# A change to a kernel

A Trainium2 kernel in raw Bass. Each change is traced through the code before it is run; then its result is given, and at the end why.

## The inputs

From the reference program:

~~~python
D_MODEL = 1024
BATCH = 1
SEQ = 1024
DEPTH = 2
DEC_BATCH = 1
DEC_SEQ = 32
PAST_LEN = 128
CHUNK = 64
N_EVEN = (DEPTH + 1) // 2
N_ODD = DEPTH // 2
PLE_DIM = 256
NORM_EPS = 1e-6
NEG_INF = -1e30
CONV_W = 4
A_WIDTH = D_MODEL // 2
A_BLOCKS = 8
A_BLK = A_WIDTH // A_BLOCKS
RG_C = 8.0
B_HEADS = 8
B_KV_HEADS = 2
B_HEAD_DIM = 64
B_GROUPS = B_HEADS // B_KV_HEADS
B_Q = B_HEADS * B_HEAD_DIM
B_KV = B_KV_HEADS * B_HEAD_DIM
WINDOW = 128
WIN_CHUNKS = WINDOW // CHUNK
L0_IN = 2 * A_WIDTH + B_Q + 2 * B_KV
L0_MIX = A_WIDTH + B_Q
C_WIDTH = D_MODEL
C_HEADS = 4
C_HEAD_DIM = C_WIDTH // C_HEADS
C_QK_BLK = 4
L1_IN = 3 * C_WIDTH + 2 * C_HEADS
D_FF = ((8 * D_MODEL + 3 * 256 - 1) // (3 * 256)) * 256
kernel_name = 'hybrid_streaming_rglru_swa_mlstm_step'
~~~

The reference program's inputs, by name, type and shape:

~~~text
x_prompt: float32 [1, 1024, 1024]
x_sample: float32 [1, 32, 1024]
cache_a_conv: float32 [1, 1, 3, 512]
state_a_h: float32 [1, 1, 512]
cache_b_k: float32 [1, 1, 128, 2, 64]
cache_b_v: float32 [1, 1, 128, 2, 64]
cache_c_conv: float32 [1, 1, 3, 1024]
state_c_C: float32 [1, 1, 4, 256, 256]
state_c_n: float32 [1, 1, 4, 256]
state_c_m: float32 [1, 1, 4]
p_prompt: float32 [2, 1, 1024, 256]
p_sample: float32 [2, 1, 32, 256]
norm_mix_g: float32 [2, 1024]
norm_ffn_g: float32 [2, 1024]
final_g: float32 [1024]
ab_w_in: float32 [1, 1024, 1792]
ab_conv_w: float32 [1, 4, 512]
ab_conv_b: float32 [1, 512]
ab_w_r: float32 [1, 8, 64, 64]
ab_b_r: float32 [1, 512]
ab_w_i: float32 [1, 8, 64, 64]
ab_b_i: float32 [1, 512]
ab_lambda: float32 [1, 512]
ab_sinks: float32 [1, 8]
ab_w_out: float32 [1, 1024, 1024]
c_w_in: float32 [1, 1024, 3080]
c_b_gate: float32 [1, 8]
c_conv_w: float32 [1, 4, 1024]
c_conv_b: float32 [1, 1024]
c_w_q: float32 [1, 256, 4, 4]
c_w_k: float32 [1, 256, 4, 4]
c_norm_g: float32 [1, 1024]
c_w_out: float32 [1, 1024, 1024]
ffn_w_in: float32 [2, 1024, 5632]
ffn_w_out: float32 [2, 2816, 1024]
ple_w_proj: float32 [2, 256, 1024]
ple_w_gate: float32 [2, 1024, 1024]
~~~

## The kernel

This version passes the check below. Parts that the changes do not touch are left out, as marked.

~~~python
from contextlib import ExitStack
import numpy as np
import concourse.bass as bass
from concourse import mybir
F32 = mybir.dt.float32
F32R = mybir.dt.float32r
ALU = mybir.AluOpType
ACT = mybir.ActivationFunctionType
AX = mybir.AxisListType
ds = bass.ds
P = 128
D = 1024
KT = D // P
TP, TS = 1024, 32
TOK = TP + TS
NT = 3
TW = TOK // NT
# ... lines 18 to 20 left out
AT = 4
# ... lines 22 to 28 left out
H = 4
# ... lines 30 to 38 left out
B0_FFN = B0_OUT + B_OUT0
B0_PLE = B0_FFN + B_FFN
B1_GATE = B0_PLE + B_PLE
# ... lines 42 to 45 left out
B1_FFN = B1_OUT + 8
B1_PLE = B1_FFN + B_FFN
NBLK = B1_PLE + B_PLE
NW = 4
NRAW = 2
# ... lines 51 to 57 left out
NVEC = (_at + 7) // 8 * 8
# ... lines 59 to 61 left out
        self.eng, self.sem, self.n = eng, sem, 0
# ... lines 63 to 70 left out
def build(nc, I, O):
    with ExitStack() as ctx:
# ... lines 73 to 75 left out
        def sem(name):
            return ctx.enter_context(nc.semaphore(name))
# ... lines 78 to 84 left out
        raw = at("raw", 0, [P, NRAW, KT * P])
        wh = at("wh", o_wh, [P, NW, KT, P], F32R)
# ... lines 87 to 98 left out
        ybuf = at("ybuf", m, [P, KT, TOK])
# ... lines 100 to 111 left out
        seeds = at("seeds", o_vecs + NVEC + 288, [P, 24])
# ... lines 113 to 144 left out
        cols = at("cols", c + 3712, [P, CH, 4, H])
        decay = at("decay", c + 3856, [P, CH, H])
# ... lines 147 to 150 left out
        vb = at("vb", c + 6580, [P, H, HC + 1])
        ob = at("ob", c + 7608, [P, H, HC])
        cs = at("cs", c + 8632, [P, H, 2, HC + 1])
        kw = at("kw", c + 10688, [P, KT, P])
        dw = at("dw", c + 11712, [P, H, P])
        sw = at("sw", c + 12224, [P, H, P])
        hb = at("hb", c + 12736, [P, H, HC])
# ... lines 158 to 160 left out
        iq = at("iq", m + 14784, [P, H, HC + 1])
# ... lines 162 to 167 left out
        vod = nc.dram_tensor("vod", [CH, P, 2 * D], F32, kind="Internal").ap()
        arowd = nc.dram_tensor("arowd", [H, CH * P], F32, kind="Internal").ap()
        raw_landed = [sem(f"raw_landed{i}") for i in range(NRAW)]
# ... lines 171 to 177 stand in the diff
        acc_free = sem("acc_free")
        init_done = sem("init_done")
        vec_in = sem("vec_in")
# ... lines 181 to 189 left out
        lam_exp = sem("lam_exp")
        sp_ready = sem("sp_ready")
# ... lines 192 to 196 left out
        cconv_sent = sem("cconv_sent")
        m_kept = sem("m_kept")
        m_sent = sem("m_sent")
# ... lines 200 to 205 stand in the diff
        ss_done = sem("ss_done")
        rt_ready = sem("rt_ready")
        rstd_ready = sem("rstd_ready")
        xt_ready = sem("xt_ready")
# ... lines 210 to 221 left out
        y_ready = sem("y_ready")
# ... lines 223 to 225 left out
        fill_free = sem("fill_free")
# ... lines 227 to 301 left out
        def tail_acc(phase, u):
            return DONE0[phase] + sum(tt < NT - 1 for _, tt in TAIL[phase][SKIP[phase]:u + 1])
        def tail_free(phase, u):
# ... lines 305 to 313 stand in the diff
            return DONE0["in0"] + sum(tt < NT - 1 for _, tt in IN0[:u + 1])
        def in0_read(p):
            return FREE0["in0"] + max(u for u, (q, _) in enumerate(IN0) if q == p) + 1
# ... lines 317 to 320 left out
        def q_filled(n):
            last = (q_cols(n)[0] + q_cols(n)[1] - 1) // TW
            return 4 * last
# ... lines 324 to 343 left out
        def hilo(pe, out, whi, wlo, mhi, mlo, first, last):
            pe.matmul(out, whi, mhi, start=first, stop=False)
            pe.matmul(out, whi, mlo, start=False, stop=False)
            return pe.matmul(out, wlo, mhi, start=False, stop=last)
        @block.sync
        def _(sp):
            for p, b in enumerate((0, 1, 2, 3, 4, 5, 10, 11, 12, 13, 6, 7, 8, 9)):
                sp.wait_ge(raw_free, p + 1)
                sp.dma_start(raw[:, p % NRAW, :], I["wstream"][b]).then_inc(raw_landed[p % NRAW], 16)
                if p == 3:
                    sp.dma_start(ua[:, :, 3 + TP:6 + TP], I["a_conv"]).then_inc(m0_in, 16)
                    sp.dma_start(lbd[:, :, :, :], I["lbd"]).then_inc(m0_in, 16)
                    sp.dma_start(ident[:, :], I["ident"]).then_inc(m0_in, 16)
                    sp.dma_start(kt[:, 9 * P:10 * P], I["kc"]).then_inc(m0_in, 16)
                    sp.dma_start(vtok[:, 9, :], I["vc"]).then_inc(m0_in, 16)
            for i in range(B_IN0 // NRAW, NBLK // NRAW):
# ... lines 360 to 365 stand in the diff
            pool.memset(seeds[:, 1:2], 0.0).then_inc(block_done, NW)
            pool.memset(seeds[:, 2:3], 0.0).then_inc(acc_free, 6)
            pool.memset(seeds[:, 3:4], 0.0).then_inc(down_added, DA)
            pool.memset(seeds[:, 4:5], 0.0).then_inc(silu_done, 2)
            for j, s_ in enumerate((rt_ready, rstd_ready, ss_done, xt_ready, xl_ready, cl_ready, num_read, cup_read,
                                    hb_ready, htr_done, ple_added)):
                pool.memset(seeds[:, 8 + j:9 + j], 0.0).then_inc(s_, 1)
            for j in range(2):
                pool.memset(seeds[:, 20 + j:21 + j], 0.0).then_inc(stage_out[j], 16)
            pool.memset(seeds[:, 6:7], 0.0).then_inc(zero_ready, 1)
            zero = seeds[:, 6:7].to_broadcast([P, KT * P])
            pool.wait_ge(zero_ready, 1)
            later = {B0_FFN + 2: XLN["ffn0"] + KT * NT, B1_FFN + 2: XLN["ffn1"] + KT * NT,
                     B1_GATE + 1: XLN["mix1"] + KT * 2, B1_GATE + 2: XLN["mix1"] + KT * NT}
            for b in range(NBLK):
                j, r = b % NW, b % NRAW
                pool.wait_ge(raw_landed[r], 16 * (b // NRAW + 1))
                pool.wait_ge(block_done, b + 1)
# ... lines 384 to 387 left out
                hi = wh[:, j, :, :].rearrange("p k c -> p (k c)")
                lo = wl[:, j, :, :].rearrange("p k c -> p (k c)")
                if b in ACT_HIGH:
                    pool.wait_ge(high_made, ACT_HIGH.index(b) + 1)
                else:
                    pool.tensor_tensor(hi, raw[:, r, :], zero, ALU.add).then_inc(hi_made, 1)
                    pool.wait_ge(hi_made, b + 1 - sum(a < b for a in ACT_HIGH))
                pool.tensor_tensor(lo, raw[:, r, :], hi.bitcast(F32), ALU.subtract).then_inc(raw_free, 1)
        def split_count(b):
            return b + 1 + NRAW
# ... lines 398 to 400 left out
        def _(pe):
# ... lines 402 to 411 left out
            def tail_phase(phase, b0, ni, xl_at=None, last_chunk=None):
                for u, (j, tt) in enumerate(TAIL[phase]):
# ... lines 414 to 420 left out
                    pe.wait_ge(raw_free, split_count(b0 + j))
                    pe.wait_ge(acc_free, tail_free(phase, u) - 6)
# ... lines 423 to 429 left out
                    mm.then_inc(acc_done if tt < NT - 1 else block_done, 1)
# ... lines 431 to 433 left out
            def dense(slot, b, free, bank0, xl_at=None):
                pe.wait_ge(raw_free, split_count(b))
                for tt in range(NT):
                    pe.wait_ge(acc_free, free + tt + 1)
# ... lines 438 to 443 left out
                    mm.then_inc(acc_done if tt < NT - 1 else block_done, 1)
# ... lines 445 to 558 left out
            def ffn(layer, b0):
                xl_at = XLN[f"ffn{layer}"]
                c0 = FCH * layer
                def up(cx, b, slot0, first=False):
                    for f in range(2):
                        pe.wait_ge(raw_free, split_count(b + 2 * f + 1))
                        for tt in range(NT):
                            pair = 6 * cx + 3 * f + tt
                            if first and f == 0:
                                out = f"out{layer}"
                                last = max(u for u in range(18, 24) if tail_bank(out, u) in (2 * tt, 2 * tt + 1))
# ... lines 570 to 681 left out
            for half in range(2):
                for i in range(0, 2):
                    for pr in range(2):
# ... lines 685 to 688 left out
                        for j in range(CH):
# ... lines 690 to 692 left out
                            pe.wait_ge(acc_free, FREE0["vo1"] - 6 + 9 * pair + j + 1)
# ... lines 694 to 701 left out
                            else:
                                mm.then_inc(block_done, 2)
# ... lines 704 to 730 left out
            def chunk(n, last):
# ... lines 732 to 753 left out
                for h in (2, 3):
                    if n != 1:
                        across(h)
# ... lines 757 to 763 stand in the diff
                        pe.wait_ge(cup_read, 1 + 8 * n + u - 3)
                    pe.matmul(bank((0, 1, 4, 5)[u % 4], HC + 1), kw[:, u, :], vb[:, u // 2, :],
                              start=True, stop=True).then_inc(cup_done, 1)
            pe.wait_ge(acc_free, FREE0["vo1"] + 72)
# ... lines 768 to 779 left out
            ffn(1, B1_FFN)
# ... lines 781 to 783 left out
        def _(dve):
            step = Steps(dve, dve_step)
            def rstd_of(ni, tt):
                g = 3 * ni + tt
                dve.wait_ge(rt_ready, 1 + g + 1)
                dve.reciprocal(rstd[:, tt * TW:(tt + 1) * TW], rt[:, :]).then_inc(rstd_ready, 1)
            def low(ni, tt, k):
                sl = slice(tt * TW, (tt + 1) * TW)
# ... lines 792 to 797 left out
            def add_squares(ni, u):
                sums, sqb = tail_sums(ni)
                tt = TAIL[PHASE[ni]][u][1]
                sl = slice(tt * TW, (tt + 1) * TW)
# ... lines 802 to 804 left out
            def final(tt, k):
                sl = slice(tt * TW, (tt + 1) * TW)
                dve.wait_ge(rstd_ready, 1 + 3 * 4 + tt + 1)
                dve.scalar_tensor_tensor(ybuf[:, k, sl], x[:, k, sl], vec("g_fin", k), rstd[:, sl],
                                         ALU.mult, ALU.mult).then_inc(xt_ready, 1)
            def tail_phase(ni, add):
                skip = SKIP[PHASE[ni]]
# ... lines 812 to 821 stand in the diff
                    if ni < 4 and u >= 17:
                        for k in (0, 1):
# ... lines 824 to 834 stand in the diff
                        low(ni, 1, k)
                    for k in range(KT):
                        low(ni, 2, k)
# ... lines 838 to 844 stand in the diff
                        final(2, k)
            def unit_wait(tt, done, b):
                if tt < NT - 1:
                    dve.wait_ge(acc_done, done)
                else:
                    dve.wait_ge(block_done, done_count(b))
            def tail_unit_wait(phase, b0, u):
# ... lines 852 to 854 left out
                else:
                    dve.wait_ge(block_done, done_count(b0 + j))
            def out_phase(phase, b0, ni, layer):
                def add(u):
                    j, tt = TAIL[phase][u]
                    tail_unit_wait(phase, b0, u)
                    xs = x[:, j, tt * TW:(tt + 1) * TW]
                    dve.tensor_tensor(xs, bank(tail_bank(phase, u)), xs, ALU.add).then_inc(acc_free, 1)
# ... lines 863 to 869 left out
            def ffn(layer):
# ... lines 871 to 882 left out
                def hidden(cx, b, par):
                    def scale(v):
# ... lines 885 to 888 left out
                        else:
                            dve.wait_ge(block_done, done_count(b + 2 * f + 1))
# ... lines 891 to 903 left out
                def add(cx, b, rest=None):
                    for u in range(24):
# ... lines 906 to 910 left out
                        if u % 12 == 11:
                            dve.wait_ge(block_done, done_count(b + u // 12))
# ... lines 913 to 917 left out
                b0 = (B0_FFN, B1_FFN)[layer]
# ... lines 919 to 928 left out
            def ple(layer, b0):
# ... lines 930 to 937 left out
                dve.wait_ge(acc_free, free)
                ni = 2 + 2 * layer
                clear_sums(ni)
                def add(u):
# ... lines 942 to 944 left out
                    dve.tensor_tensor(prod[:, u % 2, :], sig[:, u % 2, :], pp[:, j, sl], ALU.mult).then_inc(acc_free, 1)
                    dve.wait_ge(acc_free, free + u + 1)
                    dve.tensor_tensor(x[:, j, sl], prod[:, u % 2, :], x[:, j, sl], ALU.add).then_inc(ple_added, 1)
                tail_phase(ni, add)
            def log1p(z, e, q, p):
                step(dve.tensor_scalar(z, e, 2.0, None, ALU.add))
                step(dve.reciprocal(z, z))
                step(dve.tensor_tensor(z, z, e, ALU.mult))
                step(dve.tensor_tensor(q, z, z, ALU.mult))
                step(dve.tensor_scalar(p, q, 1.0 / 19.0, None, ALU.mult))
                for d in range(17, 1, -2):
                    step(dve.scalar_tensor_tensor(p, p, 1.0 / d, q, ALU.add, ALU.mult))
                step(dve.scalar_tensor_tensor(p, p, 1.0, z, ALU.add, ALU.mult))
# ... lines 958 to 967 left out
            dve.scalar_tensor_tensor(ab, lam, -1.0, lam, ALU.mult, ALU.max).then_inc(lam_abs, 1)
# ... lines 969 to 977 left out
            def in0_out(u):
                p, tt = IN0[u]
                sl = slice(tt * TW, (tt + 1) * TW)
                if tt < NT - 1:
                    dve.wait_ge(acc_done, in0_done(u))
                else:
                    dve.wait_ge(block_done, done_count(B0_IN + p))
# ... lines 985 to 987 left out
                if p < 5:
                    dst, sample, off = (ua[:, p, :], 6 + TP, 3) if p < 4 else (kt[:, :], 10 * P, P)
                    if tt < NT - 1:
                        dve.tensor_tensor(dst[:, off + tt * TW:off + (tt + 1) * TW], src, r, ALU.mult).then_inc(acc_free, 1)
# ... lines 992 to 997 left out
                    dve.tensor_tensor(dst[:, sample:sample + TS], src[:, LAST:TW], r[:, LAST:TW], ALU.mult).then_inc(acc_free, 1)
                else:
                    dst = vt[:, sl] if p == 5 else ga[:, p - 6, sl] if p < 10 else qt0[:, p - 10, sl]
                    dve.tensor_tensor(dst, src, r, ALU.mult).then_inc(acc_free, 1)
# ... lines 1002 to 1004 left out
            for k in range(KT):
                low(0, 0, k)
# ... lines 1007 to 1012 stand in the diff
            outs(2, 3)
            for k in range(KT):
                low(0, 2, k)
            rstd_of(0, 1)
            input_sum(2)
            outs(4, 5, 6, 7)
            rstd_of(0, 2)
            dve.wait_ge(init_done, 2 + AT + 4)
            dve.wait_ge(m0_in, 16 * 5)
            outs(8)
            def conv(t):
                dve.wait_ge(acc_free, in0_read(t))
# ... lines 1025 to 1031 left out
                        step(ins)
                    else:
                        ins.then_inc(uc_ready, 1)
# ... lines 1035 to 1046 stand in the diff
                l1, l3 = lr1[t % 2], lr3[t % 2]
                dve.tensor_tensor(l3[:, :], l3[:, :], uc[t % 2][:, :], ALU.mult).then_inc(iu_done, 1)
                if t < AT - 1:
# ... lines 1050 to 1065 left out
            dve.wait_ge(h_ready, AT)
            outs(27)
            for t in range(AT):
# ... lines 1069 to 1072 left out
                dve.tensor_tensor(ga[:, t, TP:TOK], ua[:, t, SA:CA], ga[:, t, TP:TOK], ALU.mult).then_inc(y_ready, 1)
            step.wait()
            dve.wait_ge(y_ready, AT)
# ... lines 1076 to 1121 left out
            def y_low(tt):
                sl = slice(tt * TW, (tt + 1) * TW)
                dve.wait_ge(yh_ready, tt + 1)
                dve.tensor_tensor(xl[:, 0:4, sl], ga[:, :, sl], xh[:, 0:4, sl].bitcast(F32),
                                  ALU.subtract).then_inc(mix_low, 1)
# ... lines 1127 to 1130 left out
            def fill_add(f):
                j, tt = TAIL["out0"][f - 8]
                dve.wait_ge(fill_done, 4 + f - 8 + 1)
                if f == 8:
                    dve.wait_ge(x_in, 16)
                xs = x[:, j, tt * TW:(tt + 1) * TW]
                dve.tensor_tensor(xs, bank(7), xs, ALU.add).then_inc(fill_free, 1)
            def fill_out(f):
                j, tt = f % 4, 1 + f // 4
                sl = slice(tt * TW, (tt + 1) * TW)
                if tt < NT - 1:
                    dve.wait_ge(fill_done, f + 1)
                else:
                    dve.wait_ge(block_done, done_count(B0_IN + 10 + j))
                dve.tensor_tensor(qt0[:, j, sl], bank(7), rstd[:, sl], ALU.mult).then_inc(fill_free, 1)
# ... lines 1146 to 1148 left out
            for h in range(2 * NQ):
                if h % 2 == 0 and h // 2 - 1 in LOW_O:
# ... lines 1151 to 1155 left out
                for f in FILL.get(h - 1, ()):
                    if f < 8:
                        fill_out(f)
# ... lines 1159 to 1171 stand in the diff
            ffn(0)
            ple(0, B0_PLE)
            dve.wait_ge(x_saved, 16)
# ... lines 1175 to 1180 left out
            for tt in range(NT):
                unit_wait(tt, DONE0["g1"] + tt + 1, B1_GATE)
                sl = slice(tt * TW, (tt + 1) * TW)
                dve.wait_ge(rstd_ready, 1 + 3 * 2 + tt + 1)
                dve.tensor_tensor(gtmp[0:36, :], ps[0:36, (OFF["g1"] + tt) % 6, 0:TW], rstd[0:36, sl],
                                  ALU.mult).then_inc(acc_free, 1)
                dve.wait_ge(acc_free, FREE0["g1"] + tt + 1)
# ... lines 1188 to 1193 left out
            dve.wait_ge(acc_free, FREE0["g1"] + 3)
            dve.scalar_tensor_tensor(R[2], R[1], -1.0, R[1], ALU.mult, ALU.max).then_inc(fabs_ready, 1)
            dve.wait_ge(fexp_ready, 1)
            log1p(R[3], R[2], R[4], R[5])
# ... lines 1198 to 1219 left out
            dve.wait_ge(acc_free, FREE0["u1"] + 24)
# ... lines 1221 to 1283 left out
            def normalise(h):
                dve.tensor_scalar(hb[:, h, :], hb[:, h, :], st[:, 24 + 2 * h:25 + 2 * h], st[:, 44 + h:45 + h],
                                  ALU.subtract, ALU.mult).then_inc(hb_ready, 1)
# ... lines 1287 to 1289 left out
            def chunk(n, last, nxt):
# ... lines 1291 to 1299 left out
                numerator(1)
                if last is not None:
                    normalised(last)
# ... lines 1303 to 1313 stand in the diff
                                       cols[:, ds(TAKEN[n], 1), 2, :].rearrange("p a h -> p (a h)"), ALU.max))
                step(dve.reciprocal(st[:, 36:40], st[:, 32:36]))
                for u in range(4):
# ... lines 1317 to 1319 left out
                for h in range(H):
                    step.mark(dve.scalar_tensor_tensor(hb[:, h, :], iq[:, h, 0:HC], st[:, 36 + h:37 + h],
                                                       ob[:, h, :], ALU.mult, ALU.mult))
                if nxt is None:
                    for u in range(4, 8):
                        update(n, u)
                else:
                    update(n, 4)
                    update(n, 5)
                    if last is not None:
                        out_low(last)
# ... lines 1331 to 1333 left out
                for h in range(H):
                    step.mark(dve.bn_stats(st[:, 6 * h:6 * h + 6], hb[:, h, :]))
                step.wait()
                if nxt is not None:
                    decays(nxt)
                for h in range(H):
                    dve.bn_aggr(st[:, 24 + 2 * h:26 + 2 * h], st[:, 6 * h:6 * h + 6]).then_inc(var_ready, 1)
                if nxt is not None:
                    weigh(nxt)
                elif last is not None:
                    out_low(last)
# ... lines 1345 to 1353 left out
            for h in range(H):
                normalise(h)
# ... lines 1356 to 1361 left out
        def _(act):
            def squares(tt):
                act.wait_ge(xt_in[tt], 16)
                act.wait_ge(ss_done, 1 + tt)
                sl = slice(tt * TW, (tt + 1) * TW)
                for k in range(KT):
                    act.activation(sqx[:, (KT * tt + k) % 12, :], x[:, k, sl], ACT.Square).then_inc(sq_ready, 1)
            def root(ni, tt):
                g = 3 * ni + tt
                act.wait_ge(ss_done, 1 + g + 1)
                act.wait_ge(rstd_ready, 1 + g)
                act.activation(rt[:, :], bank(6 + tt % 2), ACT.Sqrt, bias=vec("eps"), scale=1.0 / D).then_inc(rt_ready, 1)
            def high(ni, tt, k):
                gname = ("g_mix0", "g_ffn0", "g_mix1", "g_ffn1")[ni]
                sl = slice(tt * TW, (tt + 1) * TW)
                act.activation(xh[:, k, sl], x[:, k, sl], ACT.Copy, scale=vec(gname, k)).then_inc(xh_ready, 1)
            def input_squares(tt):
                sl = slice(tt * TW, (tt + 1) * TW)
                for k in range(KT):
                    n = KT * tt + k
# ... lines 1382 to 1395 stand in the diff
                for k in range(KT):
                    high(0, 2, k)
                root(0, 1)
                input_squares(2)
                root(0, 2)
                act.dma_start(dist[:, :, :], I["dist"]).then_inc(dist_in, 16)
            def square(ni, u, sem, count):
                j, tt = TAIL[PHASE[ni]][u]
                sqb = tail_sums(ni)[1]
                act.wait_ge(sem, count)
# ... lines 1406 to 1416 stand in the diff
                if ni < 4:
                    if u >= 16:
                        for k in (0, 1):
                            high(ni, (u - 16) // 4, 2 * ((u - 16) % 4) + k)
                    if ni != 2 and u in (19, 23):
                        root(ni, (u - 19) // 4)
                    if u == 23:
                        for k in range(KT):
                            high(ni, 2, k)
# ... lines 1426 to 1440 stand in the diff
                        square(ni, u, fill_free, 8 + u + 1)
                    else:
                        square(ni, u, acc_free, tail_free(phase, u))
                    if u in (7, 8):
                        kk = u - 7
                        act.wait_ge(p_in, 16 * (layer + 1))
                        act.activation(ph[:, kk, :], praw[:, kk, :], ACT.Copy).then_inc(ph_ready, 1)
                    tail_norm(ni, u)
            def ffn(layer):
                c0 = FCH * layer
                def hidden(cx, b, par, outs):
                    if outs:
                        act.wait_ge(down_added, DA + 24 * (cx - 1))
                    def high(v):
                        f, tt = v // 3, v % 3
                        act.wait_ge(h32_ready, 6 * cx + v + 1)
                        act.activation(hh[:, par, f, tt * TW:(tt + 1) * TW], tmpb[:, v % 3, :],
                                       ACT.Copy).then_inc(hh_ready, 1)
# ... lines 1459 to 1464 left out
                b0 = (B0_FFN, B1_FFN)[layer]
                act.wait_ge(xl_ready, 1 + XLN[f"ffn{layer}"] + KT * NT)
                hidden(c0, b0, 0, False)
                for i in range(0, FCH // 2):
                    for j in range(2):
                        hidden(c0 + 1 + 2 * i + j, b0 + 4 + 12 * i + 6 * j, (j + 1) % 2, True)
            def ple(layer, b0):
                act.wait_ge(down_added, DA + 24 * FCH * (layer + 1))
                off = OFF[f"proj{layer}"]
                for tt in range(NT):
                    sl = slice(tt * TW, (tt + 1) * TW)
                    for k in range(KT):
                        act.activation(xh[:, k, sl], x[:, k, sl], ACT.Copy).then_inc(xh_ready, 1)
                    for mo in range(KT):
# ... lines 1479 to 1481 left out
                        else:
                            act.wait_ge(block_done, done_count(b0 + 1))
                        act.activation(pp[:, mo, sl], bank((u + off) % 6), ACT.Copy).then_inc(acc_free, 1)
                phase, ni = f"gate{layer}", 2 + 2 * layer
                for u, (j, tt) in enumerate(TAIL[phase]):
                    if tt < NT - 1:
                        act.wait_ge(acc_done, tail_acc(phase, u))
                    else:
                        act.wait_ge(block_done, done_count(b0 + 2 + j))
                    act.wait_ge(acc_free, FREE0[phase] + u - 1)
# ... lines 1492 to 1499 left out
            def unit_wait(tt, done, b):
                if tt < NT - 1:
                    act.wait_ge(acc_done, done)
                else:
                    act.wait_ge(block_done, done_count(b))
            def load_x(tt):
# ... lines 1506 to 1512 stand in the diff
            act.wait_ge(lam_abs, 1)
            act.activation(asmall[:, 0, :], asmall[:, 6, :], ACT.Exp, scale=-1.0).then_inc(lam_exp, 1)
            input_norm()
            def gelu(t):
                act.wait_ge(acc_free, in0_read(6 + t))
                act.activation(ga[:, t, :], ga[:, t, :], ACT.Gelu_apprx_tanh).then_inc(gelu_done, 1)
            def gates(t):
                act.activation(seeds[:, 7:8], seeds[:, 0:1], ACT.Sigmoid)
                if t >= 2:
                    act.wait_ge(h_ready, t - 1)
                for u in range(6):
                    act.wait_ge(gate_done, 6 * t + u + 1)
                    dst, b = ((lr1, "b_r"), (lr3, "b_i"))[u // 3]
                    sl = slice((u % 3) * 353, (u % 3 + 1) * 353)
# ... lines 1527 to 1534 left out
            def root_of_a(t):
                act.wait_ge(et_ready, 2 * t + 2)
                act.wait_ge(iu_done, t + 1)
                act.activation(uc[t % 2][:, :], lr1[t % 2][:, :], ACT.Sqrt, scale=4.0).then_inc(sq4_ready, 1)
            def values(j):
                act.wait_ge(vtr_done, j + 1)
                if j < 2:
                    act.activation(vtok[:, 4 * j + 1:4 * j + 5, :].rearrange("p a d -> p (a d)"), ps[:, 6 + j, :],
                                   ACT.Copy).then_inc(v_ready, 1)
                else:
                    act.activation(vtok[0:TS, 10, :], ps[0:TS, 6, 0:P], ACT.Copy).then_inc(v_ready, 1)
            gates(0)
            act.wait_ge(sp_ready, 2)
            powers_of_a(0)
            root_of_a(0)
            act.wait_ge(aconv_kept, AT)
            act.dma_start(O["a_conv_o"], atail[:, :, :, :].rearrange("p t a j -> p t (a j)")).then_inc(aconv_sent, 16)
            gates(1)
            powers_of_a(1)
# ... lines 1554 to 1566 stand in the diff
            for t in range(AT):
                gelu(t)
            act.wait_ge(h_ready, AT)
            act.activation(asmall[:, 2, :], ua[:, :, TP - 1], ACT.Copy).then_inc(ah_kept, 1)
            act.activation(asmall[:, 3, :], ua[:, :, CA - 1], ACT.Copy).then_inc(ah_kept, 1)
            act.wait_ge(ah_kept, 2)
            act.dma_start(O["a_h_o"], asmall[:, 2:4, :]).then_inc(ah_sent, 16)
# ... lines 1574 to 1581 left out
            def copy_p(h):
# ... lines 1583 to 1587 left out
                if w == P:
                    act.activation(pts[:, :, :].rearrange("p a q -> p (a q)"), src, ACT.Copy).then_inc(pt_out, 1)
                else:
                    act.activation(pts[:, :, 0:w], src.rearrange("p (a q) -> p a q", q=P)[:, :, 0:w],
                                   ACT.Copy).then_inc(pt_out, 1)
            def out_high(n):
# ... lines 1594 to 1596 left out
                dst = xh[:, 4:8, col:col + w] if n in LOW_O else qt0[:, :, col:col + w]
                act.activation(dst, src, ACT.Copy).then_inc(oh_ready, 1)
            def y_high(tt):
                sl = slice(tt * TW, (tt + 1) * TW)
                act.activation(xh[:, 0:4, sl], ga[:, :, sl], ACT.Copy).then_inc(yh_ready, 1)
            exps(0)
            for h in range(2 * NQ):
# ... lines 1604 to 1620 stand in the diff
                    act.wait_ge(s_done, 2 * NQ)
                    act.wait_ge(mix_low, LOW_O012)
                    act.dma_start(x[:, 4:8, :], I["xT"][:, 4:8, :]).then_inc(x_in, 16)
            out_high(NQ - 1)
            act.wait_ge(mix_low, LOW_O[NQ - 1])
            act.dma_start(praw[:, :, :], I["pT"][0]).then_inc(p_in, 16)
# ... lines 1627 to 1629 left out
            act.dma_start(cbd[:, :, :, :], I["cbd"]).then_inc(c_in, 16)
            act.dma_start(sel[:, :, :], I["sel"]).then_inc(c_in, 16)
            act.dma_start(cmask[:, :], I["cmask"]).then_inc(c_in, 16)
            act.wait_ge(x_saved, 16)
            act.wait_ge(xl_ready, 1 + XLN["mix1"] + KT * NT)
            act.dma_start(uu[:, :, 3 + TP:6 + TP], I["c_conv"]).then_inc(c_in, 16)
            act.wait_ge(c_in, 64)
            act.wait_ge(pads_ready, 3)
            def u_out(n, j):
                for tt in range(NT):
# ... lines 1640 to 1642 left out
                    if tt < NT - 1:
                        act.activation(dst[:, 3 + tt * TW:3 + (tt + 1) * TW], src, ACT.Copy).then_inc(acc_free, 1)
                    else:
                        act.activation(dst[:, 3 + tt * TW:3 + TP], src[:, 0:LAST], ACT.Copy)
                        act.activation(dst[:, 6 + TP:6 + TOK], src[:, LAST:TW], ACT.Copy).then_inc(acc_free, 1)
            def row_exps():
                act.wait_ge(rows_log, 1)
                act.activation(rsmall[:, 60:62], rows[:, 3, TP - 1:TOK:TS], ACT.Copy).then_inc(m_kept, 1)
                act.wait_ge(m_kept, 1)
                act.dma_start(arowd, arow[:, :]).then_inc(arow_sent, 16)
                act.dma_start(O["m_o"], rsmall[:, 60:62]).then_inc(m_sent, 16)
# ... lines 1654 to 1662 left out
            act.wait_ge(acc_free, FREE0["u1"] + 24)
            act.activation(seeds[:, 5:6], seeds[:, 0:1], ACT.Copy).then_inc(block_done, 1)
            row_exps()
            act.wait_ge(cols_done, 1)
            act.activation(cols[:, :, :, :].rearrange("p c q h -> p (c q h)"), ps[:, 6, 0:CH * 4 * H],
                           ACT.Copy).then_inc(cols_out, 1)
            act.activation(decay[:, :, :].rearrange("p c h -> p h c"),
                           ps[:, 6, 256:256 + CH * H].rearrange("p (h c) -> p h c", h=H), ACT.Copy).then_inc(cols_out, 1)
            by_token = ps[:, 6, 320:320 + 4 * CH].rearrange("p (c q) -> p c q", q=4)
            act.activation(rcol[:, 0:CH - 1], by_token[:, 0:CH - 1, 0], ACT.Copy).then_inc(cols_out, 1)
            act.activation(rcol[0:TS, CH - 1:CH], by_token[0:TS, CH - 1, 0:1], ACT.Copy).then_inc(cols_out, 1)
            act.wait_ge(cols_out, 4)
            act.dma_start(cs[:, :, :, :], I["c0"]).then_inc(c0_in, 16)
            act.wait_ge(ctail_ready, 2)
            act.dma_start(O["c_conv_o"], ctail[:, :, :, :].rearrange("p t a j -> p t (a j)")).then_inc(cconv_sent, 16)
# ... lines 1678 to 1681 left out
            def vo_out(pair, pr, it, func, j):
# ... lines 1683 to 1685 left out
                else:
                    act.wait_ge(block_done, done_count(B1_VO + 2 * pair + 1))
                act.wait_ge(stage_out[u % 2], 16 + 16 * (CH * it + u // 2))
                act.activation(stage[:, u % 2, :], ps[:, (u + OFF["vo1"]) % 6, 0:2 * P], func,
                               scale=rcol[:, j:j + 1]).then_inc(acc_free, 1)
                act.wait_ge(acc_free, FREE0["vo1"] + CH * pair + j + 1)
# ... lines 1692 to 1699 left out
            def load_v(n):
                act.dma_start(vb[:, :, 0:HC], vod[TAKEN[n], :, 0:D].rearrange("p (h e) -> p h e", h=H)).then_inc(v_in, 16)
# ... lines 1702 to 1704 left out
            def load_o(n):
                act.dma_start(ob[:, :, :], vod[TAKEN[n], :, D:2 * D].rearrange("p (h e) -> p h e", h=H)).then_inc(o_in, 16)
            def keys_queries(n):
                for w, (dst, sc, b0) in enumerate(((ck, HC ** -0.5, 2), (cq, 1.0, 6))):
                    act.wait_ge(qk_done, 2 * n + w + 1)
                    act.activation(dst[:, :, :].rearrange("p a t -> p (a t)"),
                                   ps[:, b0:b0 + 2, :].rearrange("p b t -> p (b t)"),
                                   ACT.Copy, scale=sc).then_inc(qk_out, 1)
# ... lines 1713 to 1731 left out
            def deviation(n):
                act.wait_ge(var_ready, 4 * n + 4)
                act.activation(st[:, 40:44], st[:, 25:32:2], ACT.Sqrt, bias=vec("eps")).then_inc(sd_ready, 1)
            def chunk(n, last, nxt):
# ... lines 1736 to 1747 left out
                if nxt is not None:
# ... lines 1749 to 1753 left out
                    if n == 0:
                        act.dma_start(O["c_o"][1], cs[:, :, :, :]).then_inc(c_sent, 16)
                    act.activation(seeds[:, 7:8], seeds[:, 0:1], ACT.Exp)
# ... lines 1757 to 1764 left out
            act.wait_ge(acc_free, FREE0["vo1"] + 72)
# ... lines 1766 to 1776 left out
            act.dma_start(O["c_o"][0], cs[:, :, :, :]).then_inc(c_sent, 16)
            act.wait_ge(cl_ready, 1 + 2 * CH)
            act.wait_ge(c_sent, 32)
            act.dma_start(praw[:, :, :], I["pT"][1]).then_inc(p_in, 16)
# ... lines 1781 to 1787 stand in the diff
    return v.reshape(-1, P).T
def blocks(w):
    n = w.shape[1] // P
# ... lines 1791 to 1801 left out
_OUT = {"yT": (P, KT, TOK), "a_conv_o": (P, AT, 6), "a_h_o": (P, 2, AT), "k_o": (P, P + TS), "v_o": (P, P + TS),
        "c_conv_o": (P, KT, 6), "c_o": (2, P, H, 2, HC + 1), "m_o": (H, 2)}
def kernel(x_prompt, x_sample, cache_a_conv, state_a_h, cache_b_k, cache_b_v, cache_c_conv, state_c_C, state_c_n,
# ... lines 1805 to 1814 left out
    a["xT"] = feature_major(x_prompt, x_sample)
# ... lines 1816 to 1854 left out
    put("lam", tiles(ab_lambda[0]))
# ... lines 1856 to 1905 left out
~~~

## The check

Each version is built for the chip and then run in the instruction-level simulator with its race detector on. The run must end, and the outputs must be finite and agree with the reference within bounds. A version can fail by a data race, a semaphore race, a deadlock, NaN or inf, wrong values, a read of memory that it has not written, or a refusal by the build. The simulator fills memory that was never written with NaN and refuses most reads of bytes that still belong to an earlier tile.

## Change 1, to the kernel above

~~~diff
--- before.py
+++ after.py
@@ -171,7 +171,7 @@
         raw_free = sem("raw_free")
         hi_made = sem("hi_made")
         high_made = sem("high_made")
-        ACT_HIGH = [b for b0 in (B0_FFN, B1_GATE, B1_FFN) for b in (b0, b0 + 1)]
+        ACT_HIGH = [1, 2, 3] + [b for b0 in (B0_FFN, B1_GATE, B1_FFN) for b in (b0, b0 + 1)]
         zero_ready = sem("zero_ready")
         block_done = sem("block_done")
         acc_done = sem("acc_done")
@@ -200,6 +200,7 @@
         c_sent = sem("c_sent")
         y_sent = sem("y_sent")
         x_in = sem("x_in")
+        x0a_in = sem("x0a_in")
         xt_in = [sem(f"xt_in{i}") for i in range(NT)]
         sq_ready = sem("sq_ready")
         sq_added = sem("sq_added")
@@ -305,9 +306,10 @@
             return FREE0[phase] + u - SKIP[phase] + 1
         def tail_bank(phase, u):
             return (OFF[phase] + u - SKIP[phase]) % 6
-        FILL = {0: (3,), 2: (4,), 3: (5,), 4: (6,), 6: (7,), 9: (8,), 10: (9,), 11: (10,), 12: (11,),
-                13: (12,), 14: (13,), 16: (14,), 17: (15,)}
-        LOW_Y, LOW_O012, LOW_O = (1, 2, 4), 5, {3: 3, 4: 6, 5: 7, 6: 8, 7: 9, 8: 10}
+        FILL = {0: (3,), 1: (4,), 2: (5,), 3: (6,), 4: (7,), 8: (8,), 9: (9,), 10: (10,), 11: (11,),
+                13: (12,), 14: (13,), 15: (14,), 16: (15,)}
+        LOW_Y, LOW_O012, LOW_O = (1, 2, 3), 4, {3: 5, 4: 6, 5: 7, 6: 8, 7: 9, 8: 10}
+        Y_AT = {1: 0, 2: 1, 5: 2}
         IN0 = ([(p, tt) for tt in range(NT) for p in range(4)] + [(p, tt) for p in range(4, 10) for tt in range(NT)]
                + [(p, 0) for p in range(10, 14)])
         def in0_done(u):
@@ -360,6 +362,12 @@
                 for j in range(NRAW):
                     sp.wait_ge(raw_free, NRAW * i + j + 1)
                     sp.dma_start(raw[:, j, :], I["wstream"][NRAW * i + j]).then_inc(raw_landed[j], 16)
+            for tt in range(NT):
+                sl = slice(tt * TW, (tt + 1) * TW)
+                for k in range(0, KT, 4):
+                    sp.wait_ge(xt_ready, 1 + KT * tt + k + 4)
+                    sp.dma_start(O["yT"][:, k:k + 4, sl], ybuf[:, k:k + 4, sl]).then_inc(y_sent, 16)
+            sp.wait_ge(y_sent, 16 * NT * 2)
         @block.gpsimd
         def _(pool):
             pool.memset(seeds[:, 0:1], 0.0).then_inc(raw_free, NRAW)
@@ -757,7 +765,7 @@
                     within(h)
                 pe.wait_ge(kw_ready, 4 * n + 4)
                 for u in range(8):
-                    if u == 4 and last is not None:
+                    if u == 2 and last is not None:
                         pe.wait_ge(num_read, 1 + 4 * n + 3)
                         transpose_h(last)
                     if u >= 4:
@@ -812,10 +820,6 @@
                 for u in range(max(skip - 1, 0)):
                     add_squares(ni, u)
                 for u in range(skip, 24):
-                    if ni == 4 and u == 23:
-                        rstd_of(4, 1)
-                        for k in range(3):
-                            final(1, k)
                     add(u)
                     if u >= 1:
                         add_squares(ni, u - 1)
@@ -824,11 +828,14 @@
                             low(ni, (u - 17) // 4, 2 * ((u - 17) % 4) + k)
                         if u == 20 and ni != 2:
                             rstd_of(ni, 0)
-                    if ni == 4 and u == 19:
-                        rstd_of(4, 0)
-                    if ni == 4 and 20 <= u < 23:
-                        for k in range(3 * (u - 20), min(3 * (u - 19), KT)):
+                    if ni == 4 and u in (17, 21):
+                        rstd_of(4, (u - 17) // 4)
+                    if ni == 4 and 18 <= u < 21:
+                        for k in range(3 * (u - 18), min(3 * (u - 17), KT)):
                             final(0, k)
+                    if ni == 4 and u == 22:
+                        for k in range(4):
+                            final(1, k)
                 add_squares(ni, 23)
                 if ni < 4:
                     for k in (6, 7):
@@ -838,7 +845,7 @@
                     for tt in range(0 if ni == 2 else 1, NT):
                         rstd_of(ni, tt)
                 else:
-                    for k in range(3, KT):
+                    for k in range(4, KT):
                         final(1, k)
                     rstd_of(4, 2)
                     for k in range(KT):
@@ -1007,6 +1014,12 @@
             input_sum(0)
             for k in range(KT):
                 low(0, 1, k)
+            dve.wait_ge(lam_exp, 1)
+            log1p(z_, e_, q_, p_)
+            step(dve.tensor_scalar(mx, lam, -1.0, 0.0, ALU.mult, ALU.max))
+            step(dve.scalar_tensor_tensor(mx, p_, 2.0, mx, ALU.mult, ALU.add))
+            dve.tensor_scalar(sp4, mx, 4.0, None, ALU.mult).then_inc(sp_ready, 1)
+            dve.tensor_scalar(sp8, mx, -8.0, None, ALU.mult).then_inc(sp_ready, 1)
             rstd_of(0, 0)
             outs(0, 1)
             input_sum(1)
@@ -1035,12 +1048,6 @@
             between = (((12,), (13,), (14,)), ((15,), (16,), (17,)), ((18,), (19, 20), (21,)), ((22,), (23, 24), (25, 26)))
             conv(0)
             outs(9, 10, 11)
-            dve.wait_ge(lam_exp, 1)
-            log1p(z_, e_, q_, p_)
-            step(dve.tensor_scalar(mx, lam, -1.0, 0.0, ALU.mult, ALU.max))
-            step(dve.scalar_tensor_tensor(mx, p_, 2.0, mx, ALU.mult, ALU.add))
-            dve.tensor_scalar(sp4, mx, 4.0, None, ALU.mult).then_inc(sp_ready, 1)
-            dve.tensor_scalar(sp8, mx, -8.0, None, ALU.mult).then_inc(sp_ready, 1)
             for t in range(AT):
                 dve.wait_ge(uc_ready, t + 1)
                 dve.wait_ge(gate_out, 6 * t + 6)
@@ -1159,13 +1166,10 @@
                     else:
                         fill_add(f)
                 after(h)
+                if h in Y_AT:
+                    y_low(Y_AT[h])
                 if h == 7:
-                    y_low(0)
-                    y_low(1)
-                if h == 8:
-                    y_low(2)
                     first_out_low()
-            fill_add(15)
             out_low(NQ - 1)
             dve.wait_ge(x_in, 16 * 2)
             out_phase("out0", B0_OUT, 1, 0)
@@ -1303,11 +1307,9 @@
                     normalise(0)
                 numerator(2)
                 if last is not None:
-                    normalise(1)
-                    normalise(2)
+                    for h in range(1, H):
+                        normalise(h)
                 numerator(3)
-                if last is not None:
-                    normalise(3)
                 dve.wait_ge(num_read, 1 + 4 * n + 4)
                 step(dve.scalar_tensor_tensor(st[:, 32:36], iq[:, :, HC], -1.0, iq[:, :, HC], ALU.mult, ALU.max))
                 step(dve.tensor_tensor(st[:, 32:36], st[:, 32:36],
@@ -1382,14 +1384,23 @@
                     if n >= 12:
                         act.wait_ge(in_added, (KT - 1) * ((n - 12) // KT) + max((n - 12) % KT, 1))
                     act.activation(sqx[:, n % 12, :], x[:, k, sl], ACT.Square).then_inc(sq_ready, 1)
+            def weight_high(b):
+                act.wait_ge(raw_landed[b % NRAW], 16 * (b // NRAW + 1))
+                act.wait_ge(block_done, b + 1)
+                act.activation(wh[:, b % NW, :, :].rearrange("p k c -> p (k c)"), raw[:, b % NRAW, :],
+                               ACT.Copy).then_inc(high_made, 1)
             def input_norm():
-                act.wait_ge(xt_in[0], 16)
+                weight_high(1)
                 for k in range(KT):
+                    if k % 4 == 0:
+                        act.wait_ge((x0a_in, xt_in[0])[k // 4], 16)
                     high(0, 0, k)
                 input_squares(0)
+                weight_high(2)
                 act.wait_ge(xt_in[1], 16)
                 for k in range(KT):
                     high(0, 1, k)
+                weight_high(3)
                 root(0, 0)
                 input_squares(1)
                 act.wait_ge(xt_in[2], 16)
@@ -1406,11 +1417,6 @@
                 if u >= 2:
                     act.wait_ge(sq_added, sums_at(ni, u - 2))
                 act.activation(sqb[:, u % 2, :], x[:, j, tt * TW:(tt + 1) * TW], ACT.Square).then_inc(sq_ready, 1)
-            def weight_high(b):
-                act.wait_ge(raw_landed[b % NRAW], 16 * (b // NRAW + 1))
-                act.wait_ge(block_done, b + 1)
-                act.activation(wh[:, b % NW, :, :].rearrange("p k c -> p (k c)"), raw[:, b % NRAW, :],
-                               ACT.Copy).then_inc(high_made, 1)
             def tail_norm(ni, u):
                 if ni < 4 and u in (20, 21):
                     weight_high((B0_FFN, B1_GATE, B1_FFN)[ni - 1] + u - 20)
@@ -1426,15 +1432,11 @@
                         for tt in range(0 if ni == 2 else 2, NT):
                             root(ni, tt)
                     return
-                if u == 18 or u == 22:
-                    root(4, (u - 18) // 4)
+                if u in (16, 20):
+                    root(4, (u - 16) // 4)
                 if u == 23:
-                    for tt in range(NT):
-                        if tt == 2:
-                            root(4, 2)
-                        act.wait_ge(xt_ready, 1 + KT * (tt + 1))
-                        sl = slice(tt * TW, (tt + 1) * TW)
-                        act.dma_start(O["yT"][:, :, sl], ybuf[:, :, sl]).then_inc(y_sent, 16)
+                    act.activation(seeds[:, 7:8], seeds[:, 0:1], ACT.Sqrt)
+                    root(4, 2)
             def out_phase(phase, ni, layer):
                 for u in range(24):
                     if u < SKIP[phase]:
@@ -1506,7 +1508,8 @@
                 sl = slice(tt * TW, (tt + 1) * TW)
                 act.dma_start(x[:, :, sl], I["xT"][:, :, sl]).then_inc(xt_in[tt], 16)
             act.dma_start(vecs[:, :], I["vecs"]).then_inc(vec_in, 16)
-            load_x(0)
+            act.dma_start(x[:, 0:4, 0:TW], I["xT"][:, 0:4, 0:TW]).then_inc(x0a_in, 16)
+            act.dma_start(x[:, 4:8, 0:TW], I["xT"][:, 4:8, 0:TW]).then_inc(xt_in[0], 16)
             act.dma_start(ones[:, :], I["ones"]).then_inc(const_in, 16)
             load_x(1)
             load_x(2)
@@ -1554,13 +1557,13 @@
             root_of_a(1)
             gates(2)
             powers_of_a(2)
+            act.wait_ge(acc_free, in0_read(5))
+            for j in range(3):
+                values(j)
             root_of_a(2)
-            act.wait_ge(acc_free, in0_read(5))
             act.dma_start(O["k_o"][:, 0:P], kt[:, TP:TP + P]).then_inc(kv_sent, 16)
             act.dma_start(O["k_o"][:, P:P + TS], kt[:, 10 * P:10 * P + TS]).then_inc(kv_sent, 16)
             act.dma_start(O["v_o"], vt[:, TOK - P - TS:TOK]).then_inc(kv_sent, 16)
-            for j in range(3):
-                values(j)
             gates(3)
             powers_of_a(3)
             root_of_a(3)
@@ -1604,17 +1607,17 @@
                 if h % 2 == 0 and h >= 2:
                     out_high(h // 2 - 1)
                 copy_p(h)
-                if h == 9:
+                if h == 7:
                     act.wait_ge(mix_low, LOW_Y[2])
                     act.dma_start(x[:, 0:4, :], I["xT"][:, 0:4, :]).then_inc(x_in, 16)
                 if h + 1 < 2 * NQ:
                     exps(h + 1)
+                if h in Y_AT:
+                    act.wait_ge(y_ready, AT)
+                    if Y_AT[h] > 0:
+                        act.wait_ge(fill_free, 4 * Y_AT[h])
+                    y_high(Y_AT[h])
                 if h == 7:
-                    act.wait_ge(y_ready, AT)
-                    y_high(0)
-                    y_high(1)
-                if h == 8:
-                    y_high(2)
                     act.wait_ge(oh_ready, 3)
                     act.activation(xh[:, 4:8, 0:3 * P], qt0[:, :, 0:3 * P], ACT.Copy).then_inc(yh_ready, 1)
                 if h == 16:
@@ -1781,7 +1784,6 @@
             out_phase("out1", 3, 1)
             ffn(1)
             ple(1, B1_PLE)
-            act.wait_ge(y_sent, 16 * NT)
             for s_, n_ in ((aconv_sent, 16), (kv_sent, 48), (ah_sent, 16), (cconv_sent, 16), (m_sent, 16)):
                 act.wait_ge(s_, n_)
 def tiles(v):
~~~

### Trace

1. Hunks in order.
   - `ACT_HIGH` gains blocks 1, 2, 3 (`high_made`, `hi_made`, `raw`, `wh`).
   - New semaphore `x0a_in`.
   - `FILL`, `LOW_Y`, `LOW_O012`, `LOW_O` change and `Y_AT` is new (bank 7, `fill_free`, `mix_low`).
   - SP takes the six `yT` stores (`xt_ready`, `y_sent`).
   - PE calls `transpose_h(last)` at u == 2.
   - DVE final norm: `rstd_of(4, .)` at u = 17 and 21, `final` moved (`ybuf`).
   - DVE: the `log1p` block moves ahead of `rstd_of(0, 0)` (`sp_ready`).
   - DVE: `y_low` at h = 1, 2, 5; `first_out_low` at h = 7; the closing `fill_add(15)` goes.
   - DVE chunk: `normalise(3)` moves ahead of `numerator(3)`.
   - ACT: `weight_high` moves up and is called for blocks 1 to 3; split x load; `root(4, .)` at 16, 20, 23; `values` before `root_of_a(2)`; x reload at h = 7; `y_high` by `Y_AT`; the `y_sent` wait goes.

2. Weight blocks. `block_done` starts at NW = 4, so ACT's waits for 2, 3, 4 pass. `raw_landed[b % NRAW], 16 * (b // NRAW + 1)` gives slot 1 at 16, slot 0 at 32, slot 1 at 32. Block 2's load needs `raw_free` 3 = 2 seeded + lo(0). Block 3's needs 4, hence lo(1), hence `high_made` 1, which ACT issues first. No cycle. Pool waits `high_made` 1, 2, 3 for these blocks; B0_FFN now waits 4, and ACT's increments come in that order. `hi_made` for b = 4 waits 5 - 3 = 2, and Pool has made 0 and 4. Could a raw slot be refilled under ACT's read? The refill waits `raw_free`, incremented by lo, which came after `high_made`. Closed. PE waits `raw_free`, which covers both wh and wl.

3. x load. The halves signal `x0a_in` and `xt_in[0]`. ACT waits the first at k = 0 and the second at k = 4, before `high(0, 0, k)`, and `input_squares(0)` comes after both. One DMA per semaphore, so 16 means landed. Consumers behind `xh_ready` or `sq_ready` inherit the order. The body of `low` is left out.

4. The `log1p` move. `lam_exp` is incremented by ACT just before `input_norm()`, after `lam_abs`, which DVE makes earlier. No cycle. No top-level definition lies between the new and old positions except inside `conv`, so `z_` and the rest already exist. Each op whose result a later op of the block reads goes through `step`, and ACT still waits `sp_ready` 2 before `powers_of_a(0)`. Closed.

5. Fill counts. `FILL` lists 3..15 once each, and DVE drains `FILL.get(h - 1)`. The last, 15, is issued at h = 16 and drained at h = 17, the loop's last trip if 2*NQ = 18. So removing `fill_add(15)` loses nothing. Query needs: `q_filled(n)` is 4 for n = 2 (column 383 // 352 = 1) and 8 for n = 5 (767 // 352 = 2), that is h = 4 and h = 10. Fill 3 stays at 0, and fill 7 moves from 6 to 4, earlier.

6. `mix_low` by DVE order: h = 1 gives 1, h = 2 gives 2, h = 5 gives 3, `first_out_low` at 7 gives 4. `out_low(3)` at h = 8 gives 5, then 6 at 10, 7 at 12, 8 at 14, 9 at 16, and 10 after the loop. This equals `LOW_Y = (1, 2, 3)`, `LOW_O012` = 4 and `LOW_O` {3: 5 ... 8: 10}. Fill 8 at h = 8 can need 4, met at DVE's h = 7; fill 12 stays at h = 13, after `LOW_O[5]` at h = 12.

7. Does `y_high` overwrite xh while PE still reads it for the queries? Column tile 1 is read by fills 0..3. ACT waits `fill_free` 4 at h = 2, made by DVE's `fill_out(3)` at h = 1. Tile 2 is read by fills 4..7, and ACT waits 8 at h = 5, met by `fill_out(7)` in DVE's h = 5. Tile 0 is read by IN0's last units, ahead of the scores in PE's order. ACT reaches `y_high(0)` only after `copy_p(1)`, which consumes later PE work, and the Trainium skill states that MATMULs start and complete in program order. DVE's `y_low` waits `yh_ready`, which extends the same order to xl. `first_out_low` columns 0..383 and later `out_high` columns come after ACT's h = 5 wait for all eight fills. Closed.

8. Cycle test at h = 5: ACT waits for DVE's fill, placed before DVE's `y_low(2)`, which waits for ACT. Fill 7 is issued in PE's h = 4, ahead of h = 5 work, and needs only fill 6 drained at DVE's h = 4. No ring in the printed lines. At h = 7 ACT waits `mix_low` 3, made at DVE's h = 5. The reload of x[:, 0:4] therefore still follows the last `y_low` read of `ga`. Other overlays of that range are left out.

9. `values` now precedes `root_of_a(2)`. It needs `vtr_done`, hence DVE's unit 17, in `between[1]`, before anything needing `root_of_a(2)`. PE's place for the V transposes is left out. If PE placed them behind units drained only after `sq4_ready` 3 there would be a ring; nothing printed shows that, so this stays a residual risk.

10. Layer 1 chunk. PE at u = 2 waits `num_read` 1 + 4n + 3 and, through `transpose_h`, the normalised rows. DVE makes numerators 0..2 and all normalisations before `numerator(3)`, none of them waiting for state updates. Updates u = 2, 3 use banks 4 and 5 of `(0, 1, 4, 5)[u % 4]`. Formerly the transposes came after those writes and before their reads were forced, so a shared bank would already have destroyed them; the destination line itself is left out. The `num_read` total per chunk stays 4.

11. Final norm. Four weight slots and the `high(ni, (u - 16) // 4, ...)` schedule fit tile 0 ending at u = 15 and tile 1 at u = 19. The table itself is left out. DVE adds square 15 in its trip 16 and square 19 in trip 20. ACT's `root(4, 0)` at 16 can then get `ss_done`. PE may run up to six units ahead under `tail_free(phase, u) - 6`, so its sum matmul up to about u = 22 is reachable with ACT stopped there. `root(4, 1)` needs `rstd_ready` 14, from DVE's u = 17; `root(4, 2)` needs 15, from u = 21. `rt` is thus not overwritten before its reciprocal.

12. `final(0, k)`: u = 18 does 0..2, u = 19 does 3..5, u = 20 does 6, 7. `final(1, k)`: 0..3 at u = 22 and 4..7 after the loop. Tile 2 gives 8 more, so `xt_ready` ends at 25. SP waits 5, 9, 13, 17, 21, 25, each for exactly the half it stores. Six stores give 96 = `16 * NT * 2`. SP has no weight loads left behind them. The added ACT `Sqrt` of `seeds[:, 0:1]`, which is zero, into `seeds[:, 7:8]` is a legal one-column write.

13. Weighing. No counter disagrees, and every moved access keeps a wait. The riskiest new access is ACT's early `y_high` write into xh, closed by `act.wait_ge(fill_free, 4 * Y_AT[h])`. What remains is hidden PE placement for `vtr_done` and for the final sums, where a deadlock would be the failure. The forecast is a pass.

Verdict before the run: it passes the check (chance of passing: 80 in 100).

### Result

The version passed the check. It also gave the right result on a Trainium2 chip.

## Why change 1 passed

A near version failed with a semaphore race:

~~~text
SemaphoreRace: Activation (I-25443) waits for semaphore $133 xt_in0 >= 16, which can be met by Activation (I-25432) (incremented it to 16) and also by Activation (I-25433) (incremented it to 32): on hardware the wait may pass after either.
~~~

From that version to this one:

~~~diff
--- before.py
+++ after.py
@@ -201,4 +201,5 @@
         y_sent = sem("y_sent")
         x_in = sem("x_in")
+        x0a_in = sem("x0a_in")
         xt_in = [sem(f"xt_in{i}") for i in range(NT)]
         sq_ready = sem("sq_ready")
@@ -1393,5 +1394,5 @@
                 for k in range(KT):
                     if k % 4 == 0:
-                        act.wait_ge(xt_in[0], 16 * (k // 4 + 1))
+                        act.wait_ge((x0a_in, xt_in[0])[k // 4], 16)
                     high(0, 0, k)
                 input_squares(0)
@@ -1508,6 +1509,6 @@
                 act.dma_start(x[:, :, sl], I["xT"][:, :, sl]).then_inc(xt_in[tt], 16)
             act.dma_start(vecs[:, :], I["vecs"]).then_inc(vec_in, 16)
-            for k in (0, 4):
-                act.dma_start(x[:, k:k + 4, 0:TW], I["xT"][:, k:k + 4, 0:TW]).then_inc(xt_in[0], 16)
+            act.dma_start(x[:, 0:4, 0:TW], I["xT"][:, 0:4, 0:TW]).then_inc(x0a_in, 16)
+            act.dma_start(x[:, 4:8, 0:TW], I["xT"][:, 4:8, 0:TW]).then_inc(xt_in[0], 16)
             act.dma_start(ones[:, :], I["ones"]).then_inc(const_in, 16)
             load_x(1)
~~~

The easiest place to break was the split load of the first column tile. Two ACT DMAs now fill `x[:, 0:4, 0:TW]` and `x[:, 4:8, 0:TW]`, and `high(0, 0, k)` starts on the first half before the second is awaited. The near version counted both on `xt_in[0]`, waiting for 16 and then 32. Its message says that the wait `xt_in0 >= 16` can be met by I-25432 or by I-25433. The pair is therefore named: the lower half's wait could pass on the upper half's increment.

The rule is in the message and in the Trainium skill's DMA page. Completion is not FIFO per issuing engine, and two DMAs in flight that share a semaphore can fill its count before the first has landed.

Here `x0a_in` counts only the first half and `xt_in[0]` only the second. `act.wait_ge((x0a_in, xt_in[0])[k // 4], 16)` selects the matching one at k = 0 and k = 4. `input_squares(0)` follows both waits on ACT, so it reads landed data. The unsplit load had one DMA per semaphore.

The other moved orders keep explicit waits: `fill_free` 4 and 8 before `y_high(1)` and `y_high(2)`, `high_made` 1 to 3 before Pool's low halves, and `xt_ready` 5 to 25 before the six stores.

The trace in hindsight. The forecast was right. Step 3 decided it: "One DMA per semaphore, so 16 means landed" is what the near version lacked, though step 13 ranked the `y_high` write as riskier. A statement in step 4 is false: "No top-level definition lies between the new and old positions except inside `conv`"; `def conv(t)` and `between = (...)` both stand there, though the moved block uses neither. Recounted and true: `hi_made` 2 for block 4, `mix_low` 1 to 10, `rstd_ready` 14 and 15, `xt_ready` 25, `y_sent` 96. Steps 7, 9, 10 and 11 rested on left-out PE placement or tables. The pass settles the doubts over a ring at `vtr_done` and at the final sums for the simulator, and the chip run gave the right result.

To carry over. When one load is split into two DMAs so that work can start on the first part, check that each part has its own semaphore, or that the second DMA's increment is ordered after the wait for the first part or after the first DMA's increment, because otherwise a partial count on a shared one can be met by either DMA.
